# A change to a kernel

A Trainium2 kernel in raw Bass. Each change is traced through the code before it is run; then its result is given, and at the end why.

## The inputs

From the reference program:

~~~python
D_MODEL = 1024
BATCH = 1
SEQ = 256
DEPTH = 2
CTX_LEN = 256
GRID_W = 64
HEAD_DIM = 64
A_Q_HEADS = 6
A_KV_HEADS = 2
F_GROUPS = 4
F_GROUP_CH = 64
C_Q_HEADS = 6
C_KV_HEADS = 2
WINDOW = 128
Q_BLOCK = 128
ROPE_THETA = 10000.0
AXIS_ROT = HEAD_DIM // 2
D_FF = -(-8 * D_MODEL // (3 * 256)) * 256
NORM_EPS = 1e-6
NEG_INF = -1e30
Q_A_W = A_Q_HEADS * HEAD_DIM
KV_A_W = A_KV_HEADS * HEAD_DIM
F_W = F_GROUPS * F_GROUP_CH
Q_C_W = C_Q_HEADS * HEAD_DIM
KV_C_W = C_KV_HEADS * HEAD_DIM
IN_WIDTH = Q_A_W + 2 * KV_A_W + F_W + Q_C_W + 2 * KV_C_W
MIX_WIDTH = Q_A_W + F_W + Q_C_W
NEG_INF_2 = -1e30
FORCE_SCORE = 1e6
DA_HEADS = 4
DA_HEAD_DIM = 64
DA_V_DIM = 2 * DA_HEAD_DIM
SSM_HEADS = 8
SSM_HEAD_DIM = 64
SSM_D_INNER = SSM_HEADS * SSM_HEAD_DIM
SSM_GROUPS = 2
SSM_STATE = 128
SSM_CONV = 4
SSM_CHUNK = 256
SSM_CONV_CH = SSM_D_INNER + 2 * SSM_GROUPS * SSM_STATE
NSA_HEADS = 8
NSA_KV_GROUPS = 2
NSA_HEAD_DIM = 64
NSA_CMP_BLOCK = 32
NSA_CMP_STRIDE = 16
NSA_SEL_BLOCK = 64
def setup_inputs(seed=0):
    out = dict(first_inputs(seed))
    for name, value in second_inputs(seed + 1).items():
        if name != "x":
            out[name + "_2"] = value
    return out
def setup_inputs(seed=0):
    import zlib
    import numpy as np
    out = dict(_drawn_inputs(seed))
    spreads = {}
    factors = {'g_mix': 2.932,
     'q_norm': 2.96,
     'k_norm': 3.81,
     'sink': 64.0,
     'nsa_q_gain_2': 4.528,
     'nsa_k_gain_2': 5.41,
     'mla_cq_gain_2': 3.252,
     'mla_qn_gain_2': 3.255,
     'mla_qr_gain_2': 3.277,
     'mla_kn_gain_2': 3.705,
     'mla_kr_gain_2': 4.889}
    for name, (base, spread) in spreads.items():
        noise = np.random.default_rng([zlib.crc32(name.encode()), seed]).standard_normal(out[name].shape)
        drawn = base * np.exp(spread * noise) if base else spread * noise
        out[name] = jnp.asarray(drawn.astype(out[name].dtype))
    for name, factor in factors.items():
        out[name] = (out[name] * factor).astype(out[name].dtype)
    return out
~~~

## The kernel

This version passes the check below. Parts that the changes do not touch are left out, as marked.

~~~python
import math
import numpy as np
import concourse.bass as bass
from concourse import mybir
F32 = mybir.dt.float32
F32R = mybir.dt.float32r
U32 = mybir.dt.uint32
ALU = mybir.AluOpType
ACT = mybir.ActivationFunctionType
AX_X = mybir.AxisListType.X
P = 128
T = 256
NT = T // P
D = 1024
KT = D // P
# ... lines 16 to 23 left out
PIECE = KT * P
# ... lines 25 to 51 left out
        self.sem, self.base = nc.alloc_semaphore(name), 0
# ... lines 53 to 66 left out
class Program:
    def __init__(self, nc, ap):
        self.nc, self.ap = nc, ap
        def sb(name, *shape):
            return nc.alloc_sbuf_tensor(name, [P, *shape], F32)
# ... lines 72 to 83 left out
        self.srcH = nc.alloc_sbuf_tensor("src_hi", [P, KT, T], F32R)
        self.srcL = nc.alloc_sbuf_tensor("src_lo", [P, KT, T], F32R)
        self.actH = nc.alloc_sbuf_tensor("act_hi", [P, T], F32R)
        self.actL = nc.alloc_sbuf_tensor("act_lo", [P, T], F32R)
        self.sideH = nc.alloc_sbuf_tensor("side_hi", [P, KT, NE], F32R)
        self.sideL = nc.alloc_sbuf_tensor("side_lo", [P, KT, NE], F32R)
        self.wH = nc.alloc_sbuf_tensor("w_hi", [P, 3, PIECE], F32R)
        self.wL = nc.alloc_sbuf_tensor("w_lo", [P, 3, PIECE], F32R)
# ... lines 92 to 119 left out
        self.ps = [self.psum[:, i, :] for i in range(8)]
# ... lines 121 to 124 left out
        self.w_hi = [Signal(nc, f"w_hi{i}") for i in range(3)]
        self.w_lo = [Signal(nc, f"w_lo{i}") for i in range(3)]
        self.w_used = [Signal(nc, f"w_used{i}") for i in range(3)]
# ... lines 128 to 132 left out
    def sig(self, name):
        if name not in self.names:
            self.names[name] = Signal(self.nc, name)
        return self.names[name]
# ... lines 137 to 190 left out
    def wait_chunk(self, pe, g, turn=0):
        pe.wait_ge(self.slot_loaded[g % RING].sem, 16 * turn + 16 * (g // RING + 1))
def load_small(p, jobs):
    done = p.sig("small_loaded")
    with p.nc.Block(no_gpsimd_drain=True) as block:
        @block.scalar
        def _(act):
            for dst, src in jobs:
                act.dma_start(dst, src).then_inc(done.sem, 16)
            act.wait_ge(*done(16 * len(jobs)))
        @block.vector
        def _(dve):
            chain = Chain(dve, p.sig("dve_chain"))
            chain(dve.memset(p.neg_half[:], -0.5))
    done.passed(16 * len(jobs))
def start_loads(p, act, loads):
    for dst, src in loads:
        act.dma_start(dst, src).then_inc(p.sig("small_loaded").sem, 16)
def end_loads(p, act, loads):
    p.sig("small_loaded").passed(16 * len(loads))
    if loads:
        act.wait_ge(*p.sig("small_loaded")(0))
RIDERS = [(0, c) for c in range(8, 24)] + [(1, c) for c in range(24)]
def rider_signals(p):
    return p.sig("rider_ready"), p.sig("rider_kept"), p.sig("rider_turned"), p.sig("rider_added")
def rider_load(p, sp, n):
    l, c = RIDERS[n]
    if n >= 2:
        sp.wait_ge(p.sig("rider_ready").sem, n - 1)
    sp.dma_start(p.rider[n % 2], p.ap[f"w_ada{l}"][c]).then_inc(p.rider_loaded[n % 2].sem, 16)
def rider_product(p, pe, n):
    ready, kept, turned, added = rider_signals(p)
    pe.wait_ge(p.rider_loaded[n % 2].sem, 16 * (n // 2 + 1))
    if n >= 2:
        pe.wait_ge(added.sem, n - 1)
    w = p.rider[n % 2].rearrange("p (k n) -> p k n", k=KT)
    for k in range(KT):
        j = 32 * (k % 4)
        mm = pe.matmul(p.ps[6 + n % 2][j:j + 32, 0:PC], p.wide[:, k, :], w[:, k, :], start=k < 4, stop=k >= 4)
    mm.then_inc(ready.sem, 1)
def rider_keep(p, dve, n):
    ready, kept, turned, added = rider_signals(p)
    dve.wait_ge(ready.sem, n + 1)
    dve.tensor_copy(p.part[:, n % 2, :], p.ps[6 + n % 2][:, 0:PC]).then_inc(kept.sem, 1)
def rider_turn(p, pe, n):
    ready, kept, turned, added = rider_signals(p)
    pe.wait_ge(kept.sem, n + 1)
    for i in range(2):
        mm = pe.matmul(p.ps[6 + n % 2][:, PC + 2 * i:PC + 2 * i + 2], p.part[:, n % 2, i * P:i * P + P], p.sums,
                       start=True, stop=True)
    mm.then_inc(turned.sem, 1)
def rider_add(p, dve, n):
    ready, kept, turned, added = rider_signals(p)
    l, c = RIDERS[n]
    dve.wait_ge(turned.sem, n + 1)
    dve.tensor_tensor(p.mod[:, l, 2 * c:2 * c + 2, :], p.ps[6 + n % 2][:, PC:PC + 4].rearrange("p (f v) -> p f v", v=2),
                      p.col("b_ada", l, 48)[:, 2 * c:2 * c + 2].unsqueeze(2).broadcast_to([P, 2, 2]),
                      ALU.add).then_inc(added.sem, 1)
def norm_scales(p, l, kinds):
    def after(chain, dve):
        added = p.sig("rider_added")
        dve.wait_ge(added.sem, p.riders_done)
        for i in kinds:
            for r in range(2):
                a = (8, 32)[i]
                chain(dve.scalar_tensor_tensor(out=p.scl[:, i, r, :], in0=p.mod[:, l, a:a + 8, r], scalar=1.0,
                                               in1=p.col(("g_mix", "g_ffn")[i], l), op0=ALU.add, op1=ALU.mult))
    return after
def spread_dve(p, dve, col, diag):
    dve.tensor_tensor(diag.rearrange("p (k n) -> p k n", k=KT), p.ident[:, :].unsqueeze(1).broadcast_to([P, KT, P]),
                      col.unsqueeze(2).broadcast_to([P, KT, P]), ALU.mult).then_inc(p.sig("gate_diag").sem, 1)
def spread_pe(p, pe, diag):
    pe.wait_ge(*p.sig("gate_diag")(1))
# ... lines 264 to 270 stand in the diff
        act.activation(gates[:, hf * 512:hf * 512 + 512], p.ps[6 + hf][:, :],
                       ACT.Copy).then_inc(p.sig("gate_spread").sem, 1)
def spread_passed(p):
    p.sig("gate_diag").passed(1)
    p.sig("gate_rows").passed(2)
    p.sig("gate_spread").passed(2)
def adaln(p, loads):
    nc = p.nc
    cT = p.col("c", 0, 16)
    silu = p.small[:, 0:16]
    part = p.big[:, 0:8 * PC]
    silu_e, silu_done = p.sig("silu_exp"), p.sig("ada_silu")
    ready, kept_v, kept_a = p.sig("ada_chunk_ready"), p.sig("ada_kept_dve"), p.sig("ada_kept_act")
    turned = p.sig("ada_turned")
    n = 8
    g0 = p.used
    def kept(c):
        return (kept_a if c % 2 else kept_v)(c // 2 + 1)
    with nc.Block(no_gpsimd_drain=True) as block:
        @block.sync
        def _(sp):
            p.load_stream(sp)
        @block.scalar
        def _(act):
            act.activation(p.small[:, 16:32], cT, ACT.Exp, scale=-1.0).then_inc(silu_e.sem, 1)
            start_loads(p, act, loads)
            for c in range(1, n, 2):
                act.wait_ge(*ready(c + 1))
                act.activation(part[:, c * PC:c * PC + PC], p.ps[c % 4][:, 0:PC], ACT.Copy).then_inc(kept_a.sem, 1)
            end_loads(p, act, loads)
        @block.gpsimd
        def _(pool):
            pool.memset(p.ones[:, :], 1.0).then_inc(p.sig("ones_ready").sem, 1)
        @block.tensor
        def _(pe):
            def columns(c):
                pe.wait_ge(*kept(c))
                for f in (2 * c, 2 * c + 1):
                    mm = pe.matmul(p.ps[4][:, 2 * f:2 * f + 2], part[:, f * P:f * P + P], p.sums, start=True, stop=True)
                return mm
            pe.wait_ge(*silu_done(1))
            for c in range(n):
                p.wait_chunk(pe, g0 + c)
                if c >= 4:
                    pe.wait_ge(*kept(c - 4))
                w = p.ring[:, (g0 + c) % RING, 0:KT * PC].rearrange("p (k n) -> p k n", k=KT)
                for k in range(KT):
                    j = k % 4
                    mm = pe.matmul(p.ps[c % 4][32 * j:32 * j + 32, 0:PC], p.wide[:, k, :], w[:, k, :],
                                   start=k < 4, stop=k >= 4)
                mm.then_inc(ready.sem, 1)
                pe.wait_ge(*ready(c + 1))
                pe.sem_inc(p.slot_free.sem, 1)
                if c >= 2:
                    columns(c - 2)
            columns(n - 2)
            columns(n - 1).then_inc(turned.sem, 1)
        @block.vector
        def _(dve):
            chain = Chain(dve, p.sig("dve_chain"))
            chain(dve.memset(p.wide[:, :, :], 0.0))
            chain(dve.tensor_reduce(p.sums, p.ident[:, :].rearrange("p (j v) -> p v j", j=4)[:, 0:2, :], AX_X, ALU.add))
            dve.wait_ge(*silu_e(1))
            chain(dve.tensor_scalar(p.small[:, 16:32], p.small[:, 16:32], 1.0, None, ALU.add))
            chain(dve.reciprocal(silu, p.small[:, 16:32]))
            dve.tensor_tensor(p.wide[:, :, 0:2], cT.rearrange("p (k v) -> p k v", v=2),
                              silu.rearrange("p (k v) -> p k v", v=2), ALU.mult).then_inc(silu_done.sem, 1)
            for c in range(0, n, 2):
                dve.wait_ge(*ready(c + 1))
                dve.tensor_copy(part[:, c * PC:c * PC + PC], p.ps[c % 4][:, 0:PC]).then_inc(kept_v.sem, 1)
            dve.wait_ge(*turned(1))
            bias = p.col("b_ada", 0, 48)[:, 0:16]
            chain(dve.tensor_tensor(p.mod[:, 0, 0:16, :], p.ps[4][:, 0:32].rearrange("p (f v) -> p f v", v=2),
# ... lines 344 to 424 left out
def normed_dve(p, dve, f, split):
    normed, squared, turned, kept_v, kept_a, hi, lo, final = front_signals(p)
# ... lines 427 to 443 left out
    def low(k):
        dve.wait_ge(*hi(k + 1))
        dve.tensor_tensor(p.srcL[:, k, :], h[:, k, :], p.srcH[:, k, :].bitcast(F32), ALU.subtract).then_inc(lo.sem, 1)
# ... lines 447 to 456 left out
def normed_act(p, act, f, split, loads=()):
    normed, squared, turned, kept_v, kept_a, hi, lo, final = front_signals(p)
# ... lines 459 to 477 left out
    def high(k):
        act.wait_ge(*(kept_a if k // 2 % 2 else kept_v)(2 * (k // 4) + k % 2 + 1))
        act.activation(p.srcH[:, k, :], h[:, k, :], ACT.Copy).then_inc(hi.sem, 1)
# ... lines 481 to 484 left out
def normed_pe(p, pe, f):
    normed, squared, turned, kept_v, kept_a, hi, lo, final = front_signals(p)
# ... lines 487 to 518 left out
def turned_tiles(p, f, j):
    sources, k0 = f.groups[j]
    n = len(sources) // NT
    return (p.ps[4 + j][:, 0:n * T].rearrange("p (k t) -> p k t", k=n), p.srcH[:, k0:k0 + n, :],
            p.srcL[:, k0:k0 + n, :])
def turned_act(p, act, f, split, loads=()):
    turned, hi = p.sig("x_turned"), p.sig("src_hi_ready")
    seq_done, seq_kept, out_done = mix_signals(p)
    split(0)
    for j in range(len(f.groups)):
        act.wait_ge(*turned(j + 1))
        bank, high, low = turned_tiles(p, f, j)
        act.activation(high, bank, ACT.Copy).then_inc(hi.sem, 1)
        if j == 0:
            split(1)
    if f.mix is not None:
        for c in range(2):
            act.wait_ge(*out_done(c + 1))
            act.activation(p.srcH[:, 3 + c, :], p.ps[2 + c][:, 0:T], ACT.Copy).then_inc(hi.sem, 1)
def turned_dve(p, dve, f, split):
    hi, lo = p.sig("src_hi_ready"), p.sig("src_ready")
# ... lines 540 to 545 left out
    for j in range(len(f.groups)):
        dve.wait_ge(*hi(j + 1))
        bank, high, low = turned_tiles(p, f, j)
        dve.tensor_tensor(low, bank, high.bitcast(F32), ALU.subtract).then_inc(lo.sem, 1)
        if j == 0:
            split(1)
    if f.mix is not None:
        for c in range(2):
            dve.wait_ge(*hi(len(f.groups) + c + 1))
            dve.tensor_tensor(p.srcL[:, 3 + c, :], p.ps[2 + c][:, 0:T], p.srcH[:, 3 + c, :].bitcast(F32),
                              ALU.subtract).then_inc(lo.sem, 1)
def front_begins(p, f):
    f.root0 = p.rstd.base
def front_passed(p, f):
    normed, squared, turned, kept_v, kept_a, hi, lo, final = front_signals(p)
# ... lines 561 to 572 left out
    hi.passed(f.ready[-1])
    lo.passed(f.ready[-1])
# ... lines 575 to 591 left out
def turn(p, groups):
    turned, kept_v, kept_a = p.sig("group_turned"), p.sig("group_kept_dve"), p.sig("group_kept_act")
    n = len(groups)
    with p.nc.Block(no_gpsimd_drain=True) as block:
# ... lines 596 to 611 left out
        def _(act):
            for j in range(1, n, 2):
                sources, dst = groups[j]
                act.wait_ge(*turned(j + 1))
                act.activation(dst, p.ps[j % 4][0:sources[0].shape[1], 0:dst.shape[1]],
                               ACT.Copy).then_inc(kept_a.sem, 1)
# ... lines 618 to 620 left out
def products(pe, out, pairs, start, stop):
    n = len(pairs)
    for i, ((ah, al), (bh, bl)) in enumerate(pairs):
        pe.matmul(out, ah, bh, start=start and i == 0, stop=False, skip_group_check=True)
        pe.matmul(out, ah, bl, start=False, stop=False, skip_group_check=True)
        mm = pe.matmul(out, al, bh, start=False, stop=stop and i == n - 1, skip_group_check=True)
    return mm
def split_side_hi(p, act):
    act.activation(p.sideH[:], p.side[:], ACT.Copy).then_inc(p.sig("side_hi").sem, 1)
def split_side_lo(p, dve):
    dve.wait_ge(*p.sig("side_hi")(1))
    dve.tensor_tensor(p.sideL[:], p.side[:], p.sideH[:].bitcast(F32), ALU.subtract).then_inc(p.sig("side_lo").sem, 1)
def side_product(p, pe, bank):
    mm = products(pe, bank[0:NE, 0:T],
                  [((p.sideH[:, k, :], p.sideL[:, k, :]), (p.srcH[:, k, :], p.srcL[:, k, :])) for k in range(KT)],
# ... lines 636 to 643 left out
        mm = pe.transpose(bank[:, t * NE:t * NE + NE], p.work[0:NE, 2560 + t * P:2560 + t * P + P], p.ident[0:NE, 0:NE])
    mm.then_inc(p.sig("side_turned").sem, 1)
def side_passed(p):
    for name in ("side_ready", "side_kept", "side_turned"):
        p.sig(name).passed(1)
def linear(p, front, n_tok, n_feat=0, out=None, out_feat=None, residual=None, gate=None, side=None,
           out_at=None, loads=(), front_loads=(), beside=None, split=False,
           riders=(), after=None, inline=None):
    nc = p.nc
    ready, taken, src_ready = p.sig("chunk_ready"), p.sig("chunk_taken"), p.sig("src_ready")
    n, g0 = n_tok + n_feat, p.used
    out_at = out_at or [c * PC for c in range(n_tok)]
    is_norm = isinstance(front, Normed)
    sided = p.sig("side_lo")
    split_at = min(3, n - 1)
    front_begins(p, front)
    pairs_of_banks = 3 if riders or gate is not None or side is not None else 4
    at = {}
    for m, r in riders:
        at.setdefault(m, []).append(r)
    diag = p.work[:, 1024:2048]
    with nc.Block(no_gpsimd_drain=True) as block:
        @block.sync
        def _(sp):
            p.load_stream(sp, riders)
        @block.gpsimd
        def _(pool):
            if is_norm:
                rsqrts(p, pool, [NT] * front.stats)
            if beside is not None:
                beside(pool, taken)
        @block.scalar
        def _(act):
            def high(q):
                g, b = g0 + q // 2, q % 3
                if q % 2 == 0:
                    p.wait_chunk(act, g)
                if q >= 3:
                    act.wait_ge(*p.w_used[b](q // 3))
                act.activation(p.wH[:, b, :], p.ring[:, g % RING, (q % 2) * PIECE:(q % 2 + 1) * PIECE],
                               ACT.Copy).then_inc(p.w_hi[b].sem, 1)
            (normed_act if is_norm else turned_act)(p, act, front, high, front_loads)
            for q in range(2, 2 * n):
                if q == 3:
                    start_loads(p, act, loads)
                if q == 4 and gate is not None:
                    spread_act(p, act, p.gates[:, 0, :])
                if q == 2 * split_at and split:
                    split_side_hi(p, act)
                high(q)
            end_loads(p, act, tuple(front_loads) + tuple(loads))
        @block.tensor
        def _(pe):
            (normed_pe if is_norm else turned_pe)(p, pe, front)
            def product(c, k, m, start, stop):
                b = (2 * c + k // 4) % 3
                wh, wl = [v[:, b, :].rearrange("p (k n) -> p k n", k=4)[:, k % 4, :] for v in (p.wH, p.wL)]
                ms = slice(m * P, m * P + P)
                if c < n_tok:
                    pair = (p.srcH[:, k, ms], p.srcL[:, k, ms]), (wh, wl)
                else:
                    pair = (wh[:, ms], wl[:, ms]), (p.srcH[:, k, :], p.srcL[:, k, :])
                return products(pe, p.ps[2 * (c % pairs_of_banks) + m][:, 0:PC], [pair], start, stop)
            for i, k in enumerate(front.order):
                if k // 4 not in [j // 4 for j in front.order[:i]]:
                    pe.wait_ge(*p.w_lo[k // 4](1))
                pe.wait_ge(*src_ready(front.ready[i]))
                for m in range(2):
                    mm = product(0, k, m, i == 0, i == KT - 1)
                if k // 4 not in [j // 4 for j in front.order[i + 1:]]:
                    mm.then_inc(p.w_used[k // 4].sem, 1)
            pe.wait_ge(*p.w_used[0](1))
            pe.wait_ge(*p.w_used[1](1))
# ... lines 717 to 722 stand in the diff
                c, h, b = q // 2, q % 2, q % 3
                pe.wait_ge(*p.w_lo[b](q // 3 + 1))
                if h == 0 and c >= pairs_of_banks:
                    pe.wait_ge(*taken(c - pairs_of_banks + 1))
                for m in range(2):
                    for k in range(4 * h, 4 * h + 4):
                        mm = product(c, k, m, k == 0, k == KT - 1)
                mm.then_inc(p.w_used[b].sem, 1)
                if h:
                    pe.wait_ge(*p.w_used[b](q // 3 + 1))
                    pe.sem_inc(ready.sem, 1)
                    if side is not None and c == n - 3:
                        pe.wait_ge(*sided(1))
                        side_product(p, pe, p.ps[6])
                    if side is not None and c == n - 2:
                        side_turn(p, pe, p.ps[7])
                    for r in at.get(c - 1, ()):
                        rider_turn(p, pe, r)
                    for r in at.get(c, ()):
                        rider_product(p, pe, r)
        @block.vector
        def _(dve):
            chain = Chain(dve, p.sig("dve_chain"))
            def low(q):
                g, b = g0 + q // 2, q % 3
                dve.wait_ge(*p.w_hi[b](q // 3 + 1))
                ins = dve.tensor_tensor(p.wL[:, b, :], p.ring[:, g % RING, (q % 2) * PIECE:(q % 2 + 1) * PIECE],
                                        p.wH[:, b, :].bitcast(F32), ALU.subtract)
                ins.then_inc(p.w_lo[b].sem, 1)
                if q % 2:
                    dve.wait_ge(*p.w_lo[b](q // 3 + 1))
                    dve.sem_inc(p.slot_free.sem, 1)
            if gate is not None:
                spread_dve(p, dve, gate, diag)
            (normed_dve if is_norm else turned_dve)(p, dve, front, low)
            for q in range(2, min(4, 2 * n)):
                low(q)
            for c in range(n):
                for q in (2 * c + 4, 2 * c + 5):
                    if q < 2 * n and q % 2 == 0:
                        low(q)
                dve.wait_ge(*ready(c + 1))
                if c == 0 and gate is not None:
                    dve.wait_ge(*p.sig("gate_spread")(2))
                for m in range(2):
                    bank = p.ps[2 * (c % pairs_of_banks) + m][:, 0:PC]
                    cut = slice(c * PC, c * PC + PC)
                    if c >= n_tok:
                        ins = dve.tensor_copy(out_feat[:, 2 * (c - n_tok) + m, :], bank)
                    elif residual is None:
                        w = min(PC, out.shape[2] - out_at[c])
                        ins = dve.tensor_copy(out[:, m, out_at[c]:out_at[c] + w], bank[:, 0:w])
                    elif gate is None:
                        ins = dve.tensor_tensor(residual[:, m, cut], residual[:, m, cut], bank, ALU.add)
                    else:
                        y = p.work[:, m * PC:m * PC + PC]
                        chain(dve.tensor_tensor(y, bank, p.gates[:, 0, cut], ALU.mult))
                        ins = dve.tensor_tensor(residual[:, m, cut], residual[:, m, cut], y, ALU.add)
                ins.then_inc(taken.sem, 1)
                if 2 * c + 5 < 2 * n:
                    low(2 * c + 5)
                for r in at.get(c - 1, ()):
                    rider_add(p, dve, r)
                for r in at.get(c, ()):
                    rider_keep(p, dve, r)
                if c == split_at and split:
                    split_side_lo(p, dve)
                if side is not None and c == n - 3:
                    side_keep(p, dve, p.ps[6])
                if inline is not None:
                    inline(dve, chain, c)
            if after is not None:
                after(chain, dve)
            if side is not None:
                dve.wait_ge(*p.sig("side_turned")(1))
                dve.tensor_copy(side, p.ps[7][:, 0:NT * NE].rearrange("p (m n) -> p m n", m=NT))
    ready.passed(n)
    taken.passed(n)
    if side is not None:
        side_passed(p)
    front_passed(p, front)
    if gate is not None:
        spread_passed(p)
    if split:
        p.sig("side_hi").passed(1)
        sided.passed(1)
    for b in range(3):
        k = len(range(b, 2 * n, 3))
        for s in (p.w_hi[b], p.w_lo[b], p.w_used[b]):
            s.passed(k)
    p.slot_free.passed(n)
    p.end_stream()
def ffn(p, front, residual, gate=None, loads=(), riders=(), after=None):
    nc = p.nc
    n, g0 = FC, p.used
    GATE, UP, DOWN = 0, 1, 2
    th_ready, z_ready, a_ready = p.sig("ffn_tanh"), p.sig("ffn_z"), p.sig("ffn_a_ready")
    act_hi, act_ready, out_ready = p.sig("ffn_act_hi"), p.sig("ffn_act_ready"), p.sig("ffn_out_ready")
    th = p.work[:, 0:512].rearrange("p (b t) -> p b t", b=2)
    zz = p.work[:, 512:1024].rearrange("p (b t) -> p b t", b=2)
    aT = p.work[:, 1024:1536].rearrange("p (b t) -> p b t", b=2)
    diag = p.work[:, 2048:3072]
    at = {}
    for m, r in riders:
        at.setdefault(m, []).append(r)
    src_ready = p.sig("src_ready")
    front_begins(p, front)
    def piece(c, kind):
        return p.ring[:, (g0 + c) % RING, kind * PIECE:(kind + 1) * PIECE]
    def bank(c, kind):
        return p.ps[4 + c % 2][:, kind * T:kind * T + T]
    with nc.Block(no_gpsimd_drain=True) as block:
        @block.sync
        def _(sp):
            p.load_stream(sp, riders)
        @block.gpsimd
        def _(pool):
            rsqrts(p, pool, [NT])
        @block.scalar
        def _(act):
            def hi(c, kind):
# ... lines 844 to 849 stand in the diff
            for c in range(1, n + 1):
# ... lines 851 to 863 stand in the diff
                    spread_act(p, act, p.gates[:, 1, :])
            end_loads(p, act, loads)
        @block.tensor
        def _(pe):
            normed_pe(p, pe, front)
            for c in range(n + 1):
                if c < n:
                    if c >= 2:
                        pe.wait_ge(*a_ready(c - 1))
                    for kind in (GATE, UP):
                        w = [v[:, kind, :].rearrange("p (k f) -> p k f", k=KT) for v in (p.wH, p.wL)]
                        pe.wait_ge(*p.w_lo[kind](c + 1))
                        for k in range(KT):
                            if c == 0 and kind == GATE:
                                pe.wait_ge(*src_ready(k + 1))
                            mm = products(pe, bank(c, kind), [((w[0][:, k, :], w[1][:, k, :]),
                                                               (p.srcH[:, k, :], p.srcL[:, k, :]))],
                                          k == 0, k == KT - 1)
# ... lines 882 to 892 stand in the diff
                    if c < n:
# ... lines 894 to 899 stand in the diff
                    rider_product(p, pe, r)
        @block.vector
        def _(dve):
            def lo(c, kind):
# ... lines 904 to 909 stand in the diff
            for c in range(1, n + 1):
# ... lines 911 to 916 stand in the diff
                if c < n:
                    lo(c, UP)
                dve.wait_ge(*z_ready(c))
                dve.scalar_tensor_tensor(out=aT[:, a, :], in0=zz[:, a, :], scalar=0.5, in1=bank(c - 1, UP),
                                         op0=ALU.mult, op1=ALU.mult).then_inc(a_ready.sem, 1)
# ... lines 922 to 928 stand in the diff
                    rider_add(p, dve, r)
                for r in at.get(c - 1, ()):
                    rider_keep(p, dve, r)
            chain = Chain(dve, p.sig("dve_chain"))
            if after is not None:
                after(chain, dve)
            if gate is not None:
                dve.wait_ge(*p.sig("gate_spread")(2))
            for b in range(4):
                r = residual[:, b // 2, (b % 2) * 512:(b % 2) * 512 + 512]
                dve.wait_ge(*out_ready(b + 1))
                if gate is None:
                    chain(dve.tensor_tensor(r, r, p.ps[b][:, :], ALU.add))
                else:
                    y = p.work[:, (b % 2) * 512:(b % 2) * 512 + 512]
                    cut = slice((b % 2) * 512, (b % 2) * 512 + 512)
                    chain(dve.tensor_tensor(y, p.ps[b][:, :], p.gates[:, 1, cut], ALU.mult))
                    chain(dve.tensor_tensor(r, r, y, ALU.add))
    front_passed(p, front)
    for s, k in ((th_ready, n), (z_ready, n), (act_hi, n), (act_ready, n), (a_ready, n), (out_ready, 4)):
        s.passed(k)
    for b in range(3):
        for s in (p.w_hi[b], p.w_lo[b], p.w_used[b]):
            s.passed(n - 1 if s is p.w_used[DOWN] else n)
    if gate is not None:
        spread_passed(p)
    p.slot_free.passed(n)
    p.end_stream()
def attention(p, items):
    n = len(items)
    scores, negmax, probs = p.sig("scores_ready"), p.sig("negmax_ready"), p.sig("probs_ready")
    masked, sunk = p.sig("probs_masked"), p.sig("sink_ready")
    pt_ready, pt_kept, pv, done = p.sig("pt_ready"), p.sig("pt_kept"), p.sig("pv_ready"), p.sig("attn_out")
    S = p.work[:, 0:1024].rearrange("p (b n) -> p b n", b=2)
    E = p.work[:, 1024:2048].rearrange("p (b n) -> p b n", b=2)
    PT = p.work[:, 2048:3072].rearrange("p (b n) -> p b n", b=2)
    has_valid = any(it.get("valid") is not None for it in items)
    def sinks(n):
        return sum(it.get("sink") is not None for it in items[:n])
    def nk(i):
        return items[i]["qk"][0][1].shape[1]
    def blocks(i):
        return [min(P, nk(i) - b) for b in range(0, nk(i), P)]
    with p.nc.Block(no_gpsimd_drain=True) as block:
        @block.tensor
        def _(pe):
            for i in range(n + 2):
                if i < n:
                    if i >= 2:
                        pe.wait_ge(*probs(i - 1))
                    qk = items[i]["qk"]
                    for j, (q, k) in enumerate(qk):
                        mm = pe.matmul(p.ps[i % 2][:, 0:nk(i)], q, k, start=j == 0, stop=j == len(qk) - 1)
                    mm.then_inc(scores.sem, 1)
                if 1 <= i <= n:
                    j = i - 1
                    pe.wait_ge(*(masked if has_valid else probs)(j + 1))
                    if j >= 2:
                        pe.wait_ge(*pt_kept(j - 1))
                    for b, w in enumerate(blocks(j)):
                        mm = pe.transpose(p.ps[2 + j % 2][0:w, b * P:b * P + P], E[:, j % 2, b * P:b * P + w],
                                          p.ident[:, :])
                    mm.then_inc(pt_ready.sem, 1)
                if i >= 2:
                    j = i - 2
                    pe.wait_ge(*pt_kept(j + 1))
                    if j >= 2:
                        pe.wait_ge(*done(j - 1))
                    bl, v = blocks(j), items[j]["v"]
                    for b, w in enumerate(bl):
                        mm = pe.matmul(p.ps[4 + j % 2][:, 0:v[b].shape[1]], PT[0:w, j % 2, b * P:b * P + P], v[b],
                                       start=b == 0, stop=b == len(bl) - 1)
# ... lines 1001 to 1034 left out
        def _(act):
            for i in range(n + 1):
# ... lines 1037 to 1046 left out
                if i >= 1:
# ... lines 1048 to 1052 left out
                    act.activation(PT[0:w[0], j % 2, 0:len(w) * P], p.ps[2 + j % 2][0:w[0], 0:len(w) * P],
                                   ACT.Copy).then_inc(pt_kept.sem, 1)
# ... lines 1055 to 1109 left out
def block1_attention(p, proj, l, x_tokens):
# ... lines 1111 to 1139 left out
        return sum(sink_of(i) is not None for i in range(u))
# ... lines 1141 to 1144 left out
    with p.nc.Block(no_gpsimd_drain=True) as block:
# ... lines 1146 to 1217 left out
        def _(act):
            def keep_turned(j):
# ... lines 1220 to 1222 left out
                act.activation(dst, p.ps[6 + u % 2][:, 0:dst.shape[1]], ACT.Copy).then_inc(turn_kept.sem, 1)
            def keep_probs(u):
                if u >= 2:
                    act.wait_ge(*pv(u - 1))
                for h in range(2):
                    act.wait_ge(*pt_ready(2 * u + h + 1))
                    act.activation(PT[u % 2][:, h, 0:n], p.ps[4 + h][:, 0:n], ACT.Copy).then_inc(pt_kept.sem, 1)
# ... lines 1230 to 1248 left out
        def _(dve):
            chain = Chain(dve, p.sig("dve_chain"))
            chain(dve.tensor_scalar(p.neg_sink[:, :], p.row(ROWS1, "sink"), -1.0, None, ALU.mult))
            def maxima(u):
# ... lines 1253 to 1263 left out
                else:
# ... lines 1265 to 1267 left out
                    dve.tensor_tensor(st[:, 4:6], st[:, 2:4], ns, ALU.subtract).then_inc(negmax.sem, 1)
# ... lines 1269 to 1291 left out
def block1(p, first_loads, second_loads, last_loads):
# ... lines 1293 to 1301 left out
    for l in range(2):
# ... lines 1303 to 1312 left out
        linear(p, block1_mix(px), 4, residual=x, gate=mod(l, 2, 0), riders=riders(12, (0, 0, 2, 2)) if l == 0 else ())
        ffn(p, Normed(x, p.scl[:, 1, 0, :], mod(l, 3, 0), banks=(0, 1, 2, 3)), x, mod(l, 5, 0),
            loads=() if l == 0 else last_loads, riders=riders(16, range(2, 21, 2)) if l == 0 else ())
        if l == 0:
            block1_attention(p, pc, l, False)
            linear(p, block1_mix(pc), 4, residual=ctx, gate=mod(l, 2, 1), riders=riders(26, (0, 0, 2, 2)))
# ... lines 1319 to 1329 left out
def diff_attention(p):
# ... lines 1331 to 1353 left out
    with nc.Block(no_gpsimd_drain=True) as block:
# ... lines 1355 to 1427 left out
        def _(act):
# ... lines 1429 to 1438 left out
            def keep_probs(u):
# ... lines 1440 to 1442 left out
                act.activation(PT[:, u % 2, :], p.ps[4][:, 0:3 * P], ACT.Copy).then_inc(pt_kept.sem, 1)
# ... lines 1444 to 1465 left out
        def _(dve):
# ... lines 1467 to 1517 left out
            chain(dve.tensor_tensor(lam, p.small[:, 39:40], p.small[:, 38:39], ALU.subtract))
# ... lines 1519 to 1544 left out
def mamba(p):
# ... lines 1546 to 1573 left out
    with nc.Block(no_gpsimd_drain=True) as block:
# ... lines 1575 to 1623 left out
        def _(act):
            act.wait_ge(*sums(1))
            act.activation(step.ncs.rearrange("p t h -> p (t h)"), p.ps[6][:, 0:16], ACT.Copy,
# ... lines 1627 to 1665 left out
        def _(dve):
# ... lines 1667 to 1682 left out
            def gate(t):
# ... lines 1684 to 1690 left out
            for i in range(1, 8):
                taps(i)
                activate(i - 1)
                if i in (2, 3):
                    gate(i - 2)
# ... lines 1696 to 1763 left out
def nsa(p, w1, w2):
# ... lines 1765 to 1815 left out
    with nc.Block(no_gpsimd_drain=True) as block:
# ... lines 1817 to 1931 left out
        def _(act):
            def keep_turned(j):
                act.wait_ge(*turned(j + 1))
                act.activation(job_dst(j), p.ps[4 + j % 4][:, 0:T], ACT.Copy).then_inc(kept_a.sem, 1)
            def keep_probs(u):
                if u >= 2:
                    act.wait_ge(*pv(u - 1))
                for h in range(2):
                    act.wait_ge(*pt_ready(2 * u + h + 1))
                    act.activation(PT[:, u % 2, h, :], p.ps[4 + h][:, 0:3 * P], ACT.Copy).then_inc(pt_kept.sem, 1)
# ... lines 1942 to 1972 left out
            act.activation(PTc, p.ps[7][:, 0:T], ACT.Copy).then_inc(c_kept.sem, 1)
        @block.vector
        def _(dve):
# ... lines 1976 to 2027 left out
            def compressed_step(u):
# ... lines 2029 to 2057 left out
                if u == 6:
# ... lines 2059 to 2067 left out
                    dve.tensor_tensor(s, s, cmax.unsqueeze(2).broadcast_to([P, 16, 16]),
                                      ALU.subtract).then_inc(c_shift.sem, 1)
# ... lines 2070 to 2135 left out
def mla(p, w_uq, w_ukv):
# ... lines 2137 to 2179 left out
    with nc.Block(no_gpsimd_drain=True) as block:
# ... lines 2181 to 2279 left out
        def _(act):
            def keep_low(k):
                act.wait_ge(*low_turned(k + 1))
                act.activation(cT[:, k, :], p.ps[k][:, 0:T], ACT.Copy).then_inc(low_kept_a.sem, 1)
# ... lines 2284 to 2292 left out
            def keep_values(t):
                for c in range(2):
                    src = up_bank(t, 2 + c)[:, :].rearrange("p (h d) -> p h d", h=2)
                    act.activation(v[:, t, 2 * c:2 * c + 2, :], src[:, :, P:2 * P], ACT.Copy)
                act.wait_ge(*rooted(t + 1))
                for c in range(2):
                    for h in range(2):
                        ins = act.activation(kn[:, t, 2 * c + h, :], up_bank(t, 2 + c)[:, h * T:h * T + P], ACT.Copy,
# ... lines 2301 to 2315 left out
            def keep_probs(u):
# ... lines 2317 to 2319 left out
                act.activation(PT[:, u % 2, :], p.ps[2][:, 0:3 * P], ACT.Copy).then_inc(pt_kept.sem, 1)
# ... lines 2321 to 2419 left out
def route(p, gain):
# ... lines 2421 to 2435 left out
    with nc.Block(no_gpsimd_drain=True) as block:
# ... lines 2437 to 2458 left out
        def _(dve):
# ... lines 2460 to 2468 left out
            dve.tensor_tensor(less, top[:, :, 1], top[:, :, 0], ALU.subtract).then_inc(diff.sem, 1)
# ... lines 2470 to 2501 left out
def moe(p):
    nc = p.nc
    g0 = p.used
    DOWN = 2
# ... lines 2506 to 2512 left out
    sets = ((p.wH, p.wL), (p.wH2, p.wL2))
    th_ready, half_ready, a_ready = p.sig("moe_tanh"), p.sig("moe_half"), p.sig("moe_a_ready")
    a_turned, act_hi, act_ready = p.sig("moe_a_turned"), p.sig("moe_act_hi"), p.sig("moe_act_ready")
# ... lines 2516 to 2530 left out
    def down_piece(k):
        return p.ring[:, (g0 + k) % RING, DOWN * PIECE:(DOWN + 1) * PIECE]
# ... lines 2533 to 2544 left out
    with nc.Block(no_gpsimd_drain=True) as block:
        @block.sync
        def _(sp):
            pairs = sp.value_load(p.trip[0:1, 0:1], min_val=4, max_val=8)
            with sp.Fori(1, pairs * rounds) as rnd:
                for r in range(RING):
                    for half in range(2):
                        sp.wait_ge(p.w_lo[half].sem, rnd * RING + (p.w_lo[half].base + r - 3))
                    p.load_sides(sp, (g0 + r) % RING, (rnd % (4 * rounds)) * RING + r)
                    sp.wait_ge(p.w_lo[DOWN].sem, rnd * RING + (p.w_lo[DOWN].base + r - 5))
# ... lines 2555 to 2559 left out
            for r in range(2):
                sp.wait_ge(p.w_lo[DOWN].sem, pairs * (2 * FC) + (p.w_lo[DOWN].base + r - 5))
                p.load_down(sp, (g0 + r + 2) % RING, NE * FC - 2 + r)
        @block.tensor
        def _(pe):
# ... lines 2565 to 2576 left out
            def up(i, k):
                hs = slice((k // FC % 2) * P, (k // FC % 2) * P + P)
                for half in range(2):
                    wh, wl = [v[:, half, :].rearrange("p (k n) -> p k n", k=4) for v in sets[k % 2]]
                    pe.wait_ge(*at(p.w_lo[half], i, k + 1))
                    mm = products(pe, p.ps[2 + k % 2][:, 0:2 * P],
                                  [((p.srcH[:, 4 * half + q, hs], p.srcL[:, 4 * half + q, hs]),
                                    (wh[:, q, :], wl[:, q, :])) for q in range(4)], half == 0, half == 1)
                    mm.then_inc(p.w_used[half].sem, 1)
# ... lines 2586 to 2590 left out
            def down(i, k):
                pe.wait_ge(*at(act_ready, i, k + 1))
                pe.wait_ge(*at(p.w_lo[DOWN], i, k + 1))
                wh, wl = [v[:, DOWN, :] for v in sets[k % 2]]
                ts = slice((k % 2) * P, (k % 2) * P + P)
                for hf in range(2):
                    cut = slice(hf * 512, hf * 512 + 512)
                    mm = products(pe, p.ps[hf][:, :], [((p.actH[:, ts], p.actL[:, ts]), (wh[:, cut], wl[:, cut]))],
                                  k % FC == 0, k % FC == FC - 1)
                mm.then_inc(p.w_used[DOWN].sem, 1)
            def scatter(i, j, q):
# ... lines 2602 to 2606 left out
                t, hf = q // 2, q % 2
                cut = slice(hf * 512, hf * 512 + 512)
# ... lines 2609 to 2611 left out
            def step(i, b, r, first, last):
# ... lines 2613 to 2623 left out
                if there(r, 2, first):
                    down(i, k - 2)
# ... lines 2626 to 2642 left out
        def _(act):
            between = act.value_load(p.trip[0:1, 1:2], min_val=1, max_val=5)
            def keep_job(i, j, part):
                act.wait_ge(*job_at(gathered, i, 2, 2 * j + part + 1))
                act.activation(p.srcH[:, 4 * part:4 * part + 4, (j % 2) * P:(j % 2) * P + P],
                               p.ps[G_BANK[part]][:, :].rearrange("p (k s) -> p k s", k=4),
                               ACT.Copy).then_inc(job_hi.sem, 1)
            def keep_output(i, j):
                act.wait_ge(*at(p.w_used[DOWN], i, (j + 1) * FC))
                if not (isinstance(i, int) and j == 0):
                    act.wait_ge(*job_at(scattered, i, 4, 4 * j))
                for hf in range(2):
                    act.activation(yH[:, hf * 512:hf * 512 + 512], p.ps[hf][:, :], ACT.Copy).then_inc(y_hi.sem, 1)
                act.wait_ge(*job_at(wt_turned, i, 1, j + 1))
                act.activation(WT, p.ps[5][:, 0:T], ACT.Copy).then_inc(wt_kept.sem, 1)
            def step(i, b, r, first, last):
                k = b * FC + r
                def hi_side(half):
                    if half == 0:
                        act.wait_ge(*loaded_at(p.slot_loaded, g0, i, k))
                    act.wait_ge(*at(p.w_used[half], i, k - 1))
                    act.activation(sets[k % 2][0][:, half, :], side_piece(k, half), ACT.Copy).then_inc(p.w_hi[half].sem, 1)
# ... lines 2665 to 2667 left out
                if there(r, 2, first):
                    act.wait_ge(*at(p.w_used[1], i, m + 1))
# ... lines 2670 to 2673 left out
                if there(r, 3, first):
                    act.wait_ge(*at(a_turned, i, m + 1))
                    act.wait_ge(*at(p.w_used[DOWN], i, m - 1))
                    act.activation(p.actH[:, (m % 2) * P:(m % 2) * P + P], p.ps[4][:, 0:P], ACT.Copy).then_inc(act_hi.sem, 1)
# ... lines 2678 to 2682 left out
                if there(r, 2, first):
                    act.wait_ge(*loaded_at(p.dn_loaded, 0, i, m))
                    act.wait_ge(*at(p.w_used[DOWN], i, m - 1))
                    act.activation(sets[m % 2][0][:, DOWN, :], down_piece(m), ACT.Copy).then_inc(p.w_hi[DOWN].sem, 1)
# ... lines 2687 to 2692 left out
        def _(dve):
# ... lines 2694 to 2700 left out
            def keep_rest(i, j, part):
                dve.wait_ge(*job_at(job_hi, i, 2, 2 * j + part + 1))
                ks, ss = slice(4 * part, 4 * part + 4), slice((j % 2) * P, (j % 2) * P + P)
                dve.tensor_tensor(p.srcL[:, ks, ss], p.ps[G_BANK[part]][:, :].rearrange("p (k s) -> p k s", k=4),
                                  p.srcH[:, ks, ss].bitcast(F32), ALU.subtract).then_inc(job_lo.sem, 1)
            def add_scattered(i, j, q):
                t, hf = q // 2, q % 2
                x = p.x[:, t, hf * 512:hf * 512 + 512]
# ... lines 2709 to 2712 left out
            def keep_output_rest(i, j):
                for hf in range(2):
                    cut = slice(hf * 512, hf * 512 + 512)
                    dve.wait_ge(*job_at(y_hi, i, 2, 2 * j + hf + 1))
                    dve.tensor_tensor(yL[:, cut], p.ps[hf][:, :], yH[:, cut].bitcast(F32),
                                      ALU.subtract).then_inc(y_kept.sem, 1)
            def step(i, b, r, first, last):
                k = b * FC + r
                def lo(m, piece, kind):
                    wh, wl = [v[:, kind, :] for v in sets[m % 2]]
                    dve.wait_ge(*at(p.w_hi[kind], i, m + 1))
                    dve.tensor_tensor(wl, piece, wh.bitcast(F32), ALU.subtract).then_inc(p.w_lo[kind].sem, 1)
                if r < FC:
                    lo(k, side_piece(k, 0), 0)
# ... lines 2727 to 2734 left out
                if r < FC:
                    lo(k, side_piece(k, 1), 1)
# ... lines 2737 to 2743 left out
                if there(r, 3, first):
                    ts = slice((m % 2) * P, (m % 2) * P + P)
                    dve.wait_ge(*at(act_hi, i, m + 1))
                    dve.tensor_tensor(p.actL[:, ts], p.ps[4][:, 0:P], p.actH[:, ts].bitcast(F32),
                                      ALU.subtract).then_inc(act_ready.sem, 1)
# ... lines 2749 to 2757 left out
                if there(r, 2, first):
                    lo(m, down_piece(m), DOWN)
# ... lines 2760 to 2843 left out
def kernel(**inputs):
# ... lines 2845 to 2855 left out
    def ffn_chunks(gate, up, down):
        n = gate.shape[-1] // P
        out = np.empty((n, P, 3, KT * P), gate.dtype)
        for i, w in enumerate((gate, up)):
            out[:, :, i].reshape(n, P, KT, P)[:] = w.reshape(KT, P, n, P).transpose(2, 1, 0, 3)
        out[:, :, 2] = down.reshape(n, P, D)
# ... lines 2862 to 2931 left out
~~~

## The check

Each version is built for the chip and then run in the instruction-level simulator with its race detector on. The run must end, and the outputs must be finite and agree with the reference within bounds. A version can fail by a data race, a semaphore race, a deadlock, NaN or inf, wrong values, a read of memory that it has not written, or a refusal by the build. The simulator fills memory that was never written with NaN and refuses most reads of bytes that still belong to an earlier tile. The race detector takes semaphore waits and drains, with what follows from them, as order. Queue order serves between TensorE's matmuls and transposes, except in the row-tile case below; on another engine it does not order a compute instruction's write after an earlier compute instruction's read, whatever the distance. It also counts as data races, when nothing orders them, two engines on one PSUM bank and 32-partition quadrant, reads included; two matmuls from different row tiles of one tiling mode into one bank and quadrant; and two Pool instructions in which different Q7 cores both read or both write the same 16 partitions, the cores being counted from each operand's start partition. A wait on an engine's compute instruction covers its earlier compute instructions. Most reads of SBUF or PSUM bytes last written under another tensor's name are refused, padding included.

## Change 1, to the kernel above

~~~diff
--- before.py
+++ after.py
@@ -264,7 +264,6 @@
     for hf in range(2):
         pe.matmul(p.ps[6 + hf][:, :], p.ones[:, :], diag[:, hf * 512:hf * 512 + 512], start=True,
                   stop=True).then_inc(p.sig("gate_rows").sem, 1)
-    pe.wait_ge(*p.sig("gate_spread")(2))
 def spread_act(p, act, gates):
     for hf in range(2):
         act.wait_ge(*p.sig("gate_rows")(hf + 1))
@@ -717,6 +716,7 @@
             pe.sem_inc(ready.sem, 1)
             if gate is not None:
                 spread_pe(p, pe, diag)
+                pe.wait_ge(*p.sig("gate_spread")(2))
             for r in at.get(0, ()):
                 rider_product(p, pe, r)
             for q in range(2, 2 * n):
@@ -844,6 +844,9 @@
                 if c:
                     act.wait_ge(*p.w_used[kind](c))
                 act.activation(p.wH[:, kind, :], piece(c, kind), ACT.Copy).then_inc(p.w_hi[kind].sem, 1)
+            def hi_last():
+                act.wait_ge(*p.w_used[GATE](n))
+                act.activation(p.wH[:, GATE, :], piece(n - 1, DOWN), ACT.Copy).then_inc(p.w_hi[DOWN].sem, 1)
             start_loads(p, act, loads)
             p.wait_chunk(act, g0)
             normed_act(p, act, front, lambda kind: hi(0, kind))
@@ -851,13 +854,15 @@
                 if c < n:
                     p.wait_chunk(act, g0 + c)
                     hi(c, GATE)
+                else:
+                    hi_last()
                 act.wait_ge(*p.w_used[UP](c))
                 if c >= 3:
                     act.wait_ge(*z_ready(c - 2))
                 act.activation(th[:, (c - 1) % 2, :], bank(c - 1, GATE), ACT.Tanh, scale=0.5).then_inc(th_ready.sem, 1)
                 if c < n:
                     hi(c, UP)
-                hi(c - 1, DOWN)
+                    hi(c - 1, DOWN)
                 act.wait_ge(*a_ready(c))
                 act.activation(p.actH[:, :], aT[:, (c - 1) % 2, :], ACT.Copy).then_inc(act_hi.sem, 1)
                 if c == 1 and gate is not None:
@@ -882,11 +887,12 @@
                         mm.then_inc(p.w_used[kind].sem, 1)
                 if c:
                     pe.wait_ge(*act_ready(c))
+                    down = DOWN if c < n else GATE
                     pe.wait_ge(*p.w_lo[DOWN](c))
                     for b in range(4):
                         t, hf = slice((b // 2) * P, (b // 2) * P + P), slice((b % 2) * 512, (b % 2) * 512 + 512)
                         mm = products(pe, p.ps[b][:, :], [((p.actH[:, t], p.actL[:, t]),
-                                                           (p.wH[:, DOWN, hf], p.wL[:, DOWN, hf]))],
+                                                           (p.wH[:, down, hf], p.wL[:, down, hf]))],
                                       c == 1, c == n)
                         if c == n:
                             mm.then_inc(out_ready.sem, 1)
@@ -894,6 +900,8 @@
                         mm.then_inc(p.w_used[DOWN].sem, 1)
                 if c == 1 and gate is not None:
                     spread_pe(p, pe, diag)
+                if c == 2 and gate is not None:
+                    pe.wait_ge(*p.sig("gate_spread")(2))
                 for r in at.get(c - 1, ()):
                     rider_turn(p, pe, r)
                 for r in at.get(c, ()):
@@ -904,6 +912,10 @@
                 dve.wait_ge(*p.w_hi[kind](c + 1))
                 dve.tensor_tensor(p.wL[:, kind, :], piece(c, kind), p.wH[:, kind, :].bitcast(F32),
                                   ALU.subtract).then_inc(p.w_lo[kind].sem, 1)
+            def lo_last():
+                dve.wait_ge(*p.w_hi[DOWN](n))
+                dve.tensor_tensor(p.wL[:, GATE, :], piece(n - 1, DOWN), p.wH[:, GATE, :].bitcast(F32),
+                                  ALU.subtract).then_inc(p.w_lo[DOWN].sem, 1)
             normed_dve(p, dve, front, lambda kind: lo(0, kind))
             if gate is not None:
                 spread_dve(p, dve, gate, diag)
@@ -911,6 +923,8 @@
                 a = (c - 1) % 2
                 if c < n:
                     lo(c, GATE)
+                else:
+                    lo_last()
                 dve.wait_ge(*th_ready(c))
                 dve.scalar_tensor_tensor(out=zz[:, a, :], in0=th[:, a, :], scalar=1.0, in1=bank(c - 1, GATE),
                                          op0=ALU.add, op1=ALU.mult).then_inc(z_ready.sem, 1)
@@ -922,7 +936,8 @@
                 dve.wait_ge(*act_hi(c))
                 dve.tensor_tensor(p.actL[:, :], aT[:, a, :], p.actH[:, :].bitcast(F32),
                                   ALU.subtract).then_inc(act_ready.sem, 1)
-                lo(c - 1, DOWN)
+                if c < n:
+                    lo(c - 1, DOWN)
                 dve.wait_ge(*p.w_lo[DOWN](c))
                 dve.sem_inc(p.slot_free.sem, 1)
                 for r in at.get(c - 2, ()):
~~~

### Trace

1. The diff, hunk by hunk.
 - `spread_pe` loses its closing wait on `gate_spread` 2 (banks 6 and 7).
 - `linear` regains that wait right after its call, before `rider_product`.
 - ffn, Activation: new `hi_last()` waits `w_used[GATE](n)`, reads `piece(n - 1, DOWN)`, writes `wH[:, GATE]`, increments `w_hi[DOWN]`.
 - ffn, Activation loop: at c = n `hi_last()` runs first, and `hi(c - 1, DOWN)` runs only for c < n.
 - ffn, TensorE: the last down product reads index `down = GATE` of `wH` and `wL`.
 - ffn, TensorE: the `gate_spread` wait stands at c == 2.
 - ffn, Vector: new `lo_last()` writes `wL[:, GATE]` and increments `w_lo[DOWN]`; it runs early at c = n. `lo(c - 1, DOWN)` is kept for c < n only.

2. Sizes. D_FF = 11 * 256 = 2816, and a chunk of `ffn_chunks` has P = 128 features, so FC = n = 22. The loops on Activation and Vector run c = 1..22, the TensorE loop c = 0..22. No buffer is added and no shape changes. `wH[:, GATE, hf]` takes 512 of PIECE = 1024 columns, the same as the DOWN slot, so the operands are legal where the DOWN ones were.

3. `linear` and the gate wait. TensorE issues the two row products into banks 6 and 7, then meets `pe.wait_ge(*p.sig("gate_spread")(2))` before any rider. The order of instructions is the same as before. Nothing changes there.

4. ffn and the gate wait. TensorE calls `spread_pe` at c = 1; Activation copies banks 6 and 7 in its trip 1, after `act_hi`. Can a rider write bank 6 or 7 in between? Riders are placed with `range(2,21,2)`, so the first `rider_product` stands in TensorE trip 2, after the new wait in that trip. Chunk banks are `p.ps[4 + c % 2]` and the outputs are 0 to 3, so neither touches 6 or 7. The Activation copy needs only `gate_rows` and its trip-1 work, and TensorE reaches trip 2's wait after issuing down product 2. Down product 2 needs `act_ready(2)`, which Vector makes after `act_hi(2)` from Activation trip 2, later than Activation's trip-1 spread. No cycle arises.

5. Counts of `w_hi[DOWN]` and `w_lo[DOWN]`. Activation increments `w_hi[DOWN]` through `hi(0..20, DOWN)` in trips 1..21, then `hi_last` makes it 22. Vector does the same with `w_lo[DOWN]`: 21 from `lo`, the 22nd from `lo_last`. Both totals equal n, as `s.passed(n)` records. `w_used[DOWN]` is incremented under `if c < n:`, 21 times, and `passed` takes n - 1. Every increment of one semaphore stays on one engine.

6. Is `wH[:, GATE]` free at `hi_last`? Its last readers are Vector's `lo(21, GATE)` and TensorE's GATE products of chunk 21. The products wait `w_lo[GATE](22)`, so `w_used[GATE](22)` follows both. `hi_last` waits exactly for that. `wL[:, GATE]` is written by `lo_last` after `w_hi[DOWN](22)`, which is behind the same wait. The source chunk 21 was awaited by `p.wait_chunk(act, g0 + c)` in trip 21, and its slot is freed after `w_lo[DOWN](22)`. The last down product reads GATE after `w_lo[DOWN](22)`. These buffers are ordered.

7. Can the early work deadlock? `w_used[GATE](22)` comes in TensorE trip 21, which needs `a_ready(20)` and `w_lo[GATE](22)`; the latter is made in Vector trip 21 from Activation's `hi(21, GATE)` in trip 21. `lo_last` in Vector trip 22 waits only for `hi_last`. All are earlier than what waits for them. No hang.

8. What did the removed call carry? `hi(c - 1, DOWN)` begins, for a nonzero chunk index, with `act.wait_ge(*p.w_used[kind](c))`, so in trip c it waited for `w_used[DOWN](c - 1)`. That count is met when TensorE's down product of trip c - 1 has finished. That product reads `p.actH[:, t]` and `p.actL[:, t]`. The next thing in Activation's trip c is `act.wait_ge(*a_ready(c))` and the write `act.activation(p.actH[:, :], ...)`. `actH` is a single [P, T] buffer, not doubled. So the question is whether another wait guards it at c = 22.

9. Ordinary trips. Trip 2: `hi(1, DOWN)` waits `w_used[DOWN](1)`, so down product 1 is finished before `actH` is rewritten. Trip 21: `hi(20, DOWN)` waits `w_used[DOWN](20)`; down product 20 is finished. Both are safe.

10. Trip 22. Activation waits in turn for:
 - `w_used[GATE](22)`, from the GATE products of chunk 21, in TensorE trip 21;
 - `w_used[UP](22)`, from the UP products of chunk 21, same trip;
 - `z_ready(20)` and `a_ready(22)`, from Vector.
TensorE trip 21 issues GATE, UP, and only afterwards waits `act_ready(21)` and issues down product 21. The first two waits therefore cover nothing of down product 21. Its increment, `w_used[DOWN]` to 21, is no longer awaited by Activation.

11. Does Vector carry the order through `a_ready(22)`? Before that increment Vector waits in trip 22 for `w_hi[DOWN](22)`, `th_ready(22)` and `z_ready(22)`, all made by Activation or itself. In trip 21 it waited for nothing of TensorE's down product 21. Rider waits reach, at most, `rider_ready` for a product placed in TensorE trip 20, ahead of trip 21's down product. The ffns other than the first have no riders at all. No path exists.

12. The accesses. Down product 21 consists of 4 banks by 2 of `[...]` products with three matmuls each, 12 matmuls of 512 columns in all (correction to the first phrase: one pair per bank, so 4 * 3 = 12). They read `actH` throughout. Meanwhile Activation may, after one tanh and two Vector operations, write `actH` for chunk 21. Vector then writes `actL` after `act_hi(22)`, equally unordered against the same matmuls. The Trainium skill says that engines run in parallel and synchronise only through semaphores, so nothing else supplies this order.

13. Weighing. Gate waits, counts, weight slots and ring reads close. The unordered write of `actH` at c = n against down product n - 1 is in every ffn call, and a detector that counts semaphore order sees it whatever the timing; wrong values would be only a possible consequence. The forecast is a data race on `act_hi` (and then `act_lo`) in the first ffn.

Verdict before the run: it fails with a data race (chance of passing: 4 in 100).

### Result

The version failed with a data race.

~~~text
RaceCondition: Single-core race (core 0)
WRITE(act_hi) without proper synchronization with prior op READ(act_hi) which is PE instruction #2739, but this WRITE is only synchronized with PE instructions through #2734.
Prior Instruction I-4663 :  PE Matmult out=[dt.float32@bank_set+512:[[4096, 128], [1, 512]]] in=[dt.float32r@w_lo_set+2560:[[3072, 128], [1, 512]], dt.float32r@act_hi_set:[[256, 128], [1, 128]]] start_tensor_calc=False stop_tensor_calc=False tile_size=(128, 128) tile_position=(0, 0) 
Current Instruction I-3098 : ACT Activation wait:S[ffn_a_ready]>=22 out=[dt.float32r@act_hi_set:[[256, 128], [1, 256]]] in=[dt.float32@work_set+1280:[[3072, 128], [1, 256]], 0, 1, 0] func=ActivationFunctionType.Copy  update:S[ffn_act_hi]++1
~~~

## Trying a fix

Steps 8 and 10 found it. The write of `act_hi` after `ffn_a_ready` 22 lacks the wait on `w_used[DOWN](21)` that `hi(21, DOWN)` carried; PE #2739 reads `w_lo` at 2560, so it belongs to down product 21, and #2734 fits the last UP matmul.

~~~diff
--- before.py
+++ after.py
@@ -864,4 +864,6 @@
                     hi(c, UP)
                     hi(c - 1, DOWN)
+                else:
+                    act.wait_ge(*p.w_used[DOWN](n - 1))
                 act.wait_ge(*a_ready(c))
                 act.activation(p.actH[:, :], aT[:, (c - 1) % 2, :], ACT.Copy).then_inc(act_hi.sem, 1)
~~~

At c = 22 Activation again waits for down product 21 before it rewrites `actH`; `actL` follows through `act_hi(22)`. The count 21 is reached in TensorE trip 21, which needs nothing from Activation trip 22, so no cycle arises. `hi_last` and the last tanh stay early, and no total changes. The weight slots, ring reads and gate waits were ordered in the trace. A fault hidden behind the first remains a small risk. Chance of passing: 94 in 100.

The patched version passed the check.

The run confirms for the checker, not for a chip since the patched version was not run on one, that the wait on `w_used[DOWN]` closes the race. It cures the fault with the order that the single `actH` needs. `hi_last` and `lo_last` stay early; the last activation copy gives up its overlap with down product 21. In the cause, `w_lo` at 2560 shows only the DOWN slot; the number 21 comes from the wait order.

## Why change 1 failed

Between two engines only waits, drains and what follows from them order a write after an earlier read; that is the checker's rule. Before the change, the wait inside `hi(c - 1, DOWN)` protected the weight slot and, by its place ahead of the copy, also `actH`. `actL` was covered through `act_hi`.

The Trainium skill ("Trainium Architecture — The Big Picture") calls unsynchronised access to the same memory a real hazard, so a chip could compute with overwritten operands; not run.

The trace in hindsight. Steps 8 to 10 decided it.

Step 11's "The ffns other than the first have no riders at all" is unsupported. `RIDERS` has 16 + 24 = 40 entries, while the printed calls appear to take 12 to 29, and part of `block1` is left out. The race does not depend on it, since riders placed up to 20 give the writes of `actH` and `actL` in trip 22 no order after down product 21.

Step 12's "4 banks by 2" was corrected there to 12 matmuls. Its "They read `actH` throughout" is too broad: in `products` two of each three matmuls read `actH` and the third reads `actL`, so eight read `actH` and four read `actL`. Its "one tanh and two Vector operations" also leaves out `hi_last` and `lo_last`, which come first in trip 22. Neither slip changes the race.

The pass settles, for the checker, the doubts on the moved gate wait and the GATE slot. The `actL` race of step 12 is absent from the patched version, where Vector's write follows `act_hi(22)` and so the restored wait.

To carry over. When a call is moved or skipped, list the waits inside it and check which later accesses to other buffers, on that engine or on one that waits for it, those waits also protected.
